# A change to a kernel

A Trainium2 kernel in raw Bass. Each change is traced through the code before it is run; then its result is given, and at the end why.

## The inputs

From the reference program:

~~~python
D_MODEL = 1024
BATCH = 1
SEQ = 512
DEPTH = 1
N_GROUPS = 4
GROUP_WIDTH = D_MODEL // N_GROUPS
HEAD_DIM = 64
GROUP_HEADS = GROUP_WIDTH // HEAD_DIM
CONV_CH = GROUP_WIDTH
CONV_WIDTH = 3
NSA_HEADS = GROUP_HEADS
CMP_LEN = 32
CMP_STRIDE = 16
SLC_LEN = 64
N_SLC = 16
WINDOW = 512
CMP_HIDDEN = GROUP_WIDTH
MLA_HEADS = GROUP_HEADS
Q_LORA = 3 * GROUP_WIDTH // 4
KV_LORA = GROUP_WIDTH // 2
NOPE_DIM = HEAD_DIM
ROPE_DIM = HEAD_DIM // 2
V_DIM = HEAD_DIM
ROPE_THETA = 10000.0
SB_HEADS = GROUP_HEADS
N_BUCKETS = 32
MAX_DISTANCE = 128
D_FF = 4 * D_MODEL
Q_BLOCK = 128
EPS = 1e-6
A_SIZES = [CONV_CH] * 3
NSA_SIZES = [NSA_HEADS * HEAD_DIM] + [HEAD_DIM] * 6 + [3 * NSA_HEADS]
MLA_SIZES = [Q_LORA, KV_LORA, ROPE_DIM]
SB_SIZES = [SB_HEADS * HEAD_DIM] * 3
IN_SIZES = A_SIZES + NSA_SIZES + MLA_SIZES + SB_SIZES
IN_COLS = sum(IN_SIZES)
f32 = jnp.float32
RET_HEADS = 4
RET_DK = 128
RET_DV = 256
RET_CHUNK = 128
GLA_HEADS = 4
GLA_DK = 128
GLA_DV = 256
GLA_RANK = 16
def setup_inputs(seed=0):
    out = dict(first_inputs(seed))
    for name, value in second_inputs(seed + 1).items():
        if name != "x":
            out[name + "_2"] = value
    return out
def setup_inputs(seed=0):
    import zlib
    import numpy as np
    out = dict(_drawn_inputs(seed))
    spreads = {}
    factors = {'conv_b': 3.803,
     'nsa_q_norm': 7.627,
     'nsa_k_norm': 7.966,
     'mla_q_a_norm': 5.567,
     'mla_kv_norm': 3.912,
     'mla_q_norm': 6.123,
     'mla_k_norm': 5.59,
     'norm2_w': 2.71,
     'ret_norm_w_2': 28.0,
     'ret_norm_b_2': 64.0,
     'gla_b_alpha_2': 13.322,
     'gla_norm_w_2': 27.656,
     'attn_sinks_2': 45.512,
     'rel_bias': 3.444,
     'out_norm_w': 3.502,
     'norm_mix_pre_2': 4.314,
     'norm_mix_post_2': 8.0,
     'norm_ffn_pre_2': 7.184,
     'norm_ffn_post_2': 8.0}
    for name, (base, spread) in spreads.items():
        noise = np.random.default_rng([zlib.crc32(name.encode()), seed]).standard_normal(out[name].shape)
        drawn = base * np.exp(spread * noise) if base else spread * noise
        out[name] = __import__('jax').numpy.asarray(drawn.astype(out[name].dtype))
    for name, factor in factors.items():
        out[name] = (out[name] * factor).astype(out[name].dtype)
    return out
~~~

## The kernel

This version passes the check below. Parts that the changes do not touch are left out, as marked.

~~~python
from contextlib import ExitStack
import numpy as np
import concourse.bass as bass
from concourse import mybir
ALU = mybir.AluOpType
ACT = mybir.ActivationFunctionType
F32 = mybir.dt.float32
F32R = mybir.dt.float32r
AX = mybir.AxisListType.X
P = 128
T = 512
N_TAB = 2 * T
NT = T // P
D = 1024
KD = D // P
# ... lines 16 to 20 left out
NH = 4
HD = 64
N_BUCKETS = 32
QKD = 96
F1 = 4 * D // P
HALF1 = F1 // 2
F2 = 2816 // P
HALF2 = F2 // 2
# ... lines 29 to 34 stand in the diff
    at = 0
# ... lines 36 to 44 left out
SWA_HEAD = [[(2 * (c // 4) + hf) * 4 + c % 4 for hf in range(2)] for c in range(8)]
IN_PARTS = ("cq", "n2", "pre", "fpre") + tuple(("ret", h) for h in range(1, 4)) + tuple(("gla", h) for h in range(4))
def plan():
    order, slots = [], {}
    def lin(name, kind, n_slots, *args):
        slots[name] = (sum(n for _, n in slots.values()), n_slots)
        order.append((kind, name) + args)
    def fm(name, src="h"):
        lin(name, "fm", 1, src)
    def together(names, src="h"):
# ... lines 55 to 60 left out
    def quarters(name, src="h"):
        def quarter(k):
            if k == 0:
                held.extend(together([name], src))
            order.append(held[0](k, k + 2))
            if k + 2 == KD:
                order.extend(held[1])
# ... lines 68 to 73 left out
    def attention(pairs, lags=(0, 1, 2, 3)):
# ... lines 75 to 82 left out
        for i, step in enumerate(main):
# ... lines 84 to 92 left out
        for step in filler[n:]:
            put(step)
    def put(step):
        if callable(step):
            step()
        else:
            order.append(step)
    def F(name, src="h"):
        return lambda: fm(name, src)
    def run(steps):
        for step in steps:
            put(step)
# ... lines 105 to 161 left out
    _, ends = together([("wout", c) for c in range(4)])
# ... lines 163 to 171 left out
    for step in [step for step in order if step[0] == "sb_scores"]:
        at = order.index(step)
# ... lines 174 to 178 left out
    def behind(step, moved):
        for m in moved:
            order.remove(m)
        at = order.index(step) + 1
# ... lines 183 to 186 left out
    behind(("att_norm", halves("mla", 1, 1)), [("att_norm", halves("mla", 1, 2))])
# ... lines 188 to 196 stand in the diff
            steps += whole(("br", b, m), "o")
# ... lines 198 to 232 left out
    for c, at in ((1, 0), (2, 3), (3, 5), (4, 8), (5, 10), (6, 13), (7, 15)):
# ... lines 234 to 264 left out
    _, ends = together([first, freed, kept, late])
# ... lines 266 to 272 left out
    for half in range(2):
# ... lines 274 to 280 left out
ORDER, SLOTS = plan()
N_SLOTS = sum(n for _, n in SLOTS.values())
WHOLE = [SLOTS[s[1]][0] for s in ORDER if s[0] == "cmp_up"]
EXTRA, FOURTH, LATE = SLOTS[("fg", 0, 0)][0], SLOTS[("wout", 3)][0], SLOTS[("fu", 0, 1)][0]
EARLY = {("wout2", 3): EXTRA, ("wout2", 5): LATE}
# ... lines 286 to 295 stand in the diff
HALVED = {name for step in ORDER if step[0] == "fmk" and step[-1] == "left" for name in step[1]}
LAST_USE = {}
for n, step in enumerate(ORDER):
    if step[0] in ("tm", "cmp_up") or step[0] == "fm" and step[1] not in TOGETHER:
        LAST_USE[SLOTS[step[1]][0]] = n
# ... lines 301 to 306 stand in the diff
SOFT_AHEAD, SOFT_LEAD = {}, 6
CONV_AT = {SLOTS[("ab", c)][0] + 2: c for c in range(2)}
LAST_MLA = max(n for n, step in enumerate(ORDER) if step[0] == "att_scores" and step[1][0][0] == "mla")
for n, step in enumerate(ORDER):
# ... lines 311 to 321 left out
U_WEIGHT = {"n1": "norm1", "n2": "norm2", "pre_u": "pre", "fpre": "fpre"}
SEMAPHORES = """x_in0 x_in1 x_in2 x_in3 x_back ones_set r_cols mask_in mixer_in kv_in ksw_in kr_in kr_turn kr_again mla_w zeros table_out sq_pe const_in wqb_in misc_in late_in alibi_in alibi_s bias_in y_out
# ... lines 324 to 330 stand in the diff
        self.at = {}
        self.n = {}
        self.sem = {}
    def did(self, name, *key, by=1):
        self.n[name] = self.n.get(name, 0) + by
        assert (name, key) not in self.at, (name, key)
        self.at[(name, key)] = self.n[name]
        return self.sem[name], by
    def after(self, name, *key):
        v = self.at.get((name, key)) or self.known.get((name, key))
        assert v or not self.known, (name, key)
        return self.sem[name], v or 1
# ... lines 343 to 346 left out
def _program(ctx, nc, a, known):
    C = Counts(known)
# ... lines 349 to 355 stand in the diff
    for b in range(8):
        for what in ("bank_full", "bank_free"):
            C.sem[f"{what}{b}"] = ctx.enter_context(nc.semaphore(f"{what}{b}"))
    def sb(name, shape, dt=F32):
        return ctx.enter_context(nc.sbuf_tensor(name, shape, dt))
    bank = [ctx.enter_context(nc.psum_tensor(f"bank{b}", [P, 512], F32)) for b in range(8)]
    x_sb = sb("x_sb", [P, KD, T])
    h_hi, h_lo = sb("h_hi", [P, KD, T], F32R), sb("h_lo", [P, KD, T], F32R)
    w_raw = sb("w_raw", [P, RAW, 1024])
    w_ring = [sb(name, [P, SPL, 1024], F32R) for name in ("w_hi_t", "w_lo_t")]
# ... lines 366 to 372 left out
    with nc.sbuf_tensor("sq_parts", [P, 3, T], F32R) as sq_r:
# ... lines 374 to 377 left out
    tmp = sb("tmp", [P, 2, T])
# ... lines 379 to 381 left out
    u2_lo05 = sb("u2_lo05", [P, 6, T], F32R)
    r_h = sb("r_h", [P, T])
    area = ExitStack()
    def sa(name, shape, dt=F32):
        return area.enter_context(nc.sbuf_tensor(name, shape, dt))
# ... lines 387 to 432 left out
    def sn(name, shape, dt=F32):
        return nsa.enter_context(nc.sbuf_tensor(name, shape, dt))
# ... lines 435 to 453 left out
    nsa.close()
    part.close()
# ... lines 456 to 464 stand in the diff
    sig = sa("sig", [P, 2, T])
    mixers = ExitStack()
    o_hl = [mixers.enter_context(nc.sbuf_tensor(n, [P, KD, T], F32R)) for n in ("o_hi", "o_lo")]
    inner = ExitStack()
    def si(name, shape, dt=F32):
        return inner.enter_context(nc.sbuf_tensor(name, shape, dt))
# ... lines 471 to 475 left out
    def sg(name, shape, dt=F32):
        return fp.enter_context(nc.sbuf_tensor(name, shape, dt))
# ... lines 478 to 503 left out
    mixers.enter_context(nc.sbuf_tensor("up to w_late", [P, KD, T], F32))
    w_late = mixers.enter_context(nc.sbuf_tensor("w_late", [P, 2, 1024], F32R))
    mixers.close()
    w_hi, w_lo = [[t[:, r] for r in range(SPL)] + [w_extra[:, n], w_fourth[:, n], w_late[:, n]] for n, t in enumerate(w_ring)]
# ... lines 508 to 511 left out
# ... lines 512 to 531 stand in the diff
    def ps(name):
        return bank[tenants[name][0]]
    slot_done = {}
# ... lines 535 to 569 left out
    for step in ORDER:
# ... lines 571 to 576 left out
    for step in ORDER:
# ... lines 578 to 584 left out
        if key in UNNORMED:
            return r_h[0:parts, 0:cols]
        return rstd_t[0:(P if key[0] == "mk" else parts), ring_at[key] % 3, 0:cols]
    def h_free(eng, key):
        last = None
        for step in ORDER[:ORDER.index(("u_half", key, 0, 0) if key == "fpre" else ("u", key, 0))]:
            if step[0] == "fm" and step[2] == "h":
# ... lines 592 to 598 stand in the diff
            eng.wait_ge(*evacuated(w[1]))
        elif w[0] == "ev":
            eng.wait_ge(*after(w[1], *w[2:]))
        else:
            eng.wait_ge(C.sem[f"x_in{w[1]}"], 16)
# ... lines 604 to 627 left out
        pb, lo = HD * hf, max(0, qt - 1)
# ... lines 629 to 656 left out
    SB_OFF = [0, 512, 896, 1152]
    sb_order = [(2 * s[1] + hf, s[2]) for s in ORDER if s[0] == "sb_scores" for hf in range(2)]
# ... lines 659 to 681 stand in the diff
            return pe.matmul(out, lhs, rhs, start=start, stop=stop, **kw)
        def mm3(out, wh, wl, xh, xl, start, stop, **kw):
            mm(out, wh, xh, start, False, **kw)
            mm(out, wh, xl, False, False, **kw)
            return mm(out, wl, xh, False, stop, **kw)
# ... lines 687 to 690 left out
        def slot_free(i, ins=None, name=None):
# ... lines 692 to 772 left out
        for step in ORDER:
# ... lines 774 to 890 left out
            elif stage == "tm":
# ... lines 892 to 898 left out
                for t in range(NT):
                    for kk in range(per):
                        k = s * per + kk
                        x_chunk_ready("h", name, k)
                        wsl = slice(kk * (1024 // per), kk * (1024 // per) + cols)
                        ts = slice(t * P, (t + 1) * P)
                        wh, wl = w_hi[RING[i]][:, wsl], w_lo[RING[i]][:, wsl]
# ... lines 906 to 911 left out
                if s == ns - 1:
# ... lines 913 to 918 stand in the diff
                hh, hl = hid1 if name[0] == "down1" else hid2
                nm = (name[0], name[1], o)
# ... lines 921 to 924 left out
                for k in range(nk):
                    g = o * nk + k
                    i = i0 + g // 8
# ... lines 928 to 934 stand in the diff
                    if k == nk - 1:
                        fill(nm, last)
# ... lines 937 to 1200 left out
                    fill(("last", c), mm(ps(("last", c))[:, 0:T // 2], ident[:], f_acc[:, c, halves_t[1]], False, True))
# ... lines 1202 to 1217 left out
    def _(act):
# ... lines 1219 to 1229 left out
        def chain(ins):
            ins.then_inc(C.sem["s_chain"], 1)
            C.n["s_chain"] = C.n.get("s_chain", 0) + 1
            act.wait_ge(C.sem["s_chain"], C.n["s_chain"])
# ... lines 1234 to 1269 left out
            act.activation(f_acc[:, KD - 1, halves_t[hf]], ps(last_f + (hf,))[:, 0:T // 2], ACT.Copy).then_inc(*did("last_c", hf))
# ... lines 1271 to 1286 left out
        def norm(key):
# ... lines 1288 to 1325 left out
            act.activation(rstd(key), ps(("ms", key))[0:rows, 0:cols], ACT.Ln, scale=scale,
                           bias=small[0:rows, e, 6:7]).then_inc(*release(("ms", key)))
# ... lines 1328 to 1331 left out
        def distance_bias(c):
# ... lines 1333 to 1345 stand in the diff
                key = step[1]
                act.wait_ge(*after("sq_v", key, len(norms[key][0]) - 1))
                act.activation(sum_high(key), sq_sum[:], ACT.Copy).then_inc(*did("sq_hi", key))
# ... lines 1349 to 1351 left out
                act.dma_start(a["table"][:, 0:N_TAB], tab).then_inc(C.sem["table_out"], 16)
# ... lines 1353 to 1407 left out
                    act.activation(sig[:, n % 2], ps(name)[:], ACT.Sigmoid).then_inc(*did("gate_s", name))
# ... lines 1409 to 1616 left out
                    act.activation(x_sb[:, c, halves_t[1]], ps(("last", c))[:, 0:T // 2], ACT.Copy).then_inc(*did("last_x", c))
# ... lines 1618 to 1629 left out
    def _(dve):
        def chain(ins):
            ins.then_inc(C.sem["v_chain"], 1)
            C.n["v_chain"] = C.n.get("v_chain", 0) + 1
            dve.wait_ge(C.sem["v_chain"], C.n["v_chain"])
        def own(name, *key):
            dve.wait_ge(*after(name, *key))
        def split(t, hi, lo, *event):
            chain(dve.tensor_copy(hi, t))
            dve.tensor_tensor(lo, t, hi.bitcast(F32), ALU.subtract).then_inc(*did(*event))
            own(*event)
        def squares(key, c):
            srcs, parts, cols, *_ = norms[key]
            if 0 < c < KD - (key not in IN_PARTS):
# ... lines 1644 to 1652 left out
                dve.tensor_tensor(sq_sum[0:parts, 0:cols], b[0] if c == 1 else sq_sum[0:parts, 0:cols], b[1],
                                  ALU.add).then_inc(*did("sq_v", key, c))
        def scaled(key, dst, src, w, parts=P):
            return dve.scalar_tensor_tensor(out=dst, in0=src, scalar=w, in1=rstd(key), op0=ALU.mult, op1=ALU.mult)
        def hidden_low(half, c):
            own("hid_s", ("up1", half, c))
# ... lines 1659 to 1664 stand in the diff
        dve.memset(ones[:], 1.0).then_inc(*did("ones_set"))
        chain(dve.memset(ones64[:], 0.0))
# ... lines 1667 to 1671 left out
        dve.wait_ge(*after("first_hi"))
        dve.tensor_tensor(w_lo[0][:, 512:1024], w_raw[:, 0, 512:1024], w_hi[0].bitcast(F32)[:, 512:1024],
                          ALU.subtract).then_inc(*did("first_lo"))
# ... lines 1675 to 1681 stand in the diff
                   .then_inc(*did("sq_lo", key))
# ... lines 1683 to 1855 left out
            elif stage == "tm" and step[2][0] == "rv":
# ... lines 1857 to 1859 left out
                for t in range(NT):
# ... lines 1861 to 1867 left out
                    ins.then_inc(*release((name, t)))
            elif stage == "tm":
                last_h = (step[2], NT - 1)
# ... lines 1871 to 1878 stand in the diff
                if name[0] == "down1" or name[1] == 1:
                    dst = x_sb[:, o] if name[0] == "down1" else f_acc[:, o]
                    if nm[0] == "down2":
                        dve.wait_ge(*evacuated(("down2", 0, o)))
                    dve.tensor_tensor(dst, ps(nm)[:], dst, ALU.add).then_inc(*release(nm))
                else:
                    dve.tensor_copy(f_acc[:, o], ps(nm)[:]).then_inc(*release(nm))
            elif stage == "cmp_x":
# ... lines 1887 to 1891 left out
                cols = slice(512 * kv, 512 * kv + 512)
                t = cmp_x[:, cols].rearrange("p (j n) -> p j n", n=32)
                chain(dve.memset(cmp_x[:, cols], 0.0))
                for half in range(2):
                    ins = dve.tensor_tensor(t[:, 8 * half:8 * half + 8, 0:N_CMP],
# ... lines 1897 to 1900 left out
            elif stage == "nsa_apply" and step[1] == "ksw":
                own("rstd", "ksw")
                rs = rstd("ksw")
                for dst, p0 in ((kw_d, HD), (ks_d, 0)):
                    ins = dve.scalar_tensor_tensor(out=dst[p0:p0 + HD], in0=ks_d[p0:p0 + HD], scalar=col("nsa_k", 1)[p0:p0 + HD],
# ... lines 1906 to 2170 left out
                dve.tensor_tensor(kf[:, h % 2], kf[:, h % 2], g_ed[:], ALU.mult).then_inc(*did("gla_v", "kd", h))
# ... lines 2172 to 2232 left out
    def _(pool):
# ... lines 2234 to 2246 left out
        def soft_parts(pair, kt):
            w = T - kt * P
            for h in (2 * pair, 2 * pair + 1):
                sp = sb_s[:, sb_order.index((h, kt)) % 2, 0:w]
                hi, lo = [half[:, h % 2, SB_OFF[kt]:SB_OFF[kt] + w] for half in (sb_hi, sb_lo)]
                pool.wait_ge(*evacuated(("z", h, kt)))
                if h >= 2 and kt == NT - 1:
                    pool.wait_ge(*full(("r", h - 2, 0)))
# ... lines 2255 to 2261 stand in the diff
                    soft_parts(*tile)
                conv(CONV_AT[i])
# ... lines 2264 to 2270 stand in the diff
                pool.wait_ge(*full(("br", 2, KD - 1)))
            elif i == FOURTH:
                pool.wait_ge(*full(("sc", ("mla", NH - 1, NT - 1))))
            elif i in BEHIND:
# ... lines 2275 to 2292 stand in the diff
                pool.wait_ge(*after("last_t", hf, c))
                pool.tensor_tensor(x_sb[:, c, side], x_sb[:, c, side], f_acc[:, c, side], ALU.add)\
                    .then_inc(*did("last_sum", hf, c))
    @block.sync
    def _(sp):
# ... lines 2298 to 2301 left out
        def bias_rows():
            sp.wait_ge(C.sem["table_out"], 16)
            t, row = a["table"].tensor, 640 + 1024
            for h in range(NH):
                first = h * row + T - CMP_LEN + 1 - CMP_STRIDE * (N_CMP - 1)
                sp.dma_start(cb_t[h * N_CMP:(h + 1) * N_CMP],
                             bass.AP(tensor=t, offset=first, ap=[[CMP_STRIDE, N_CMP], [1, T]])).then_inc(C.sem["bias_in"], 16)
# ... lines 2309 to 2315 stand in the diff
            loads.remove(moved)
            loads.insert(1 + next(n for n, step in enumerate(loads) if step[1] == ahead), moved)
# ... lines 2318 to 2324 stand in the diff
                    if i in WHOLE:
                        u = WHOLE.index(i)
                        if u >= NW:
                            sp.wait_ge(*slot_done[WHOLE[u - NW]])
# ... lines 2329 to 2340 stand in the diff
                    sp.dma_start(rb[p0:p0 + N_BUCKETS, :], a["rel_bias"]).then_inc(C.sem["misc_in"], 16)
            elif stage == "fm" and name == "cqr":
                for t, src in ((w2k[:], "w2k"), (w2v[:], "w2v"), (ident[:], "ident"), (flip4, "flip4"),
                               (rope_c[:], "rope_c"), (rope_s[:], "rope_s")):
                    sp.dma_start(t, a[src]).then_inc(C.sem["mixer_in"], 16)
# ... lines 2346 to 2421 left out
    blocks = w.reshape(nk, P, KD, P).transpose(2, 0, 1, 3).reshape(KD * nk, P, P)
    return blocks.reshape(-1, 8, P, P).transpose(0, 2, 1, 3).reshape(-1, P, 1024)
def _weights(v):
    w1 = v["w_in"][0]
    sizes = [256] * 3 + [256] + [64] * 6 + [12] + [192, 128, 32] + [256] * 3
    at = np.concatenate([[0], np.cumsum(sizes)])
# ... lines 2428 to 2431 left out
    slot = {"kvc": one(np.concatenate([kc, vc], 1)), "ksw": one(np.concatenate([ks, kw], 1)),
# ... lines 2433 to 2441 left out
    for c, s in enumerate(_fm(v["w_out"][0])):
        slot[("wout", c)] = s
    for half in range(2):
# ... lines 2445 to 2450 stand in the diff
    at = np.concatenate([[0], np.cumsum(sizes)])
    rq, rk, rv, rg, gq, gk, gv, gg, ga, sq, sk, sv, gate = [w2[:, at[i]:at[i + 1]] for i in range(len(sizes))]
# ... lines 2453 to 2462 left out
    pairs = [h for c in SWA_HEAD for h in c]
# ... lines 2464 to 2479 left out
    for half in range(2):
# ... lines 2481 to 2489 left out
    return np.concatenate([of(name, n) for name, (_, n) in SLOTS.items()])
def _params(v):
    f = v["x"].dtype
    cols = lambda w: np.pad(w, (0, -len(w) % P)).reshape(-1, P).T
# ... lines 2494 to 2507 left out
    return np.ascontiguousarray(np.concatenate(parts, axis=1).astype(f))
# ... lines 2509 to 2528 left out
    a["table"] = nc.dram_tensor("table", (NH, 640 + 1024), F32, kind="Internal").ap()
# ... lines 2530 to 2542 left out
~~~

## The check

Each version is built for the chip and then run in the instruction-level simulator with its race detector on. The run must end, and the outputs must be finite and agree with the reference within bounds. A version can fail by a data race, a semaphore race, a deadlock, NaN or inf, wrong values, a read of memory that it has not written, or a refusal by the build. The simulator fills memory that was never written with NaN and refuses most reads of bytes that still belong to an earlier tile.

## Change 1, to the kernel above

~~~diff
--- before.py
+++ after.py
@@ -29,6 +29,7 @@
 GC = 64
 NGC = T // GC
 RAW = 3
+N_ALONE = 8
 SPL = 3
 PCOL = {}
 def _columns():
@@ -188,9 +189,19 @@
     behind(("att_pv", halves("mla", 1, 0)), [("att_scores", halves("mla", 1, 3)), ("y_out", 0)])
     behind(("att_turn", halves("mla", 1, 1)), [("sq", ("y", 1), 0), ("sq", ("y", 1), 1)])
     for half in range(2):
-        for c in range(half == 0, HALF1):
+        alone = range(1, N_ALONE) if half == 0 else ()
+        for c in alone:
+            if c == N_ALONE - 1:
+                run([("st_pre", ("pair", 0, N_ALONE)), ("st_x",)])
             fm(("up1", half, c))
+            run([("st_" + what,) for what, at in (("norm", 2), ("sum", 3), ("split", 4)) if c == at])
+        if half == 0:
+            put(("st_x_rest",))
+        for c in range(N_ALONE * (half == 0), HALF1, 2):
+            lin(("pair", half, c), "pair", 2)
         down(("down1", half), HALF1, "pre")
+        if half == 0:
+            order.insert(len(order) - 1, ("st_pre", ("pair", 1, 0)))
     def branch(b, after_gates=(), whole=lambda name, src="h": [F(name, src)]):
         steps = whole(("gate", b, 0)) + whole(("gate", b, 1)) + list(after_gates)
         for m in range(KD):
@@ -286,10 +297,49 @@
 SPLIT = [i for i in range(N_SLOTS) if i not in WHOLE and i not in EARLY.values()]
 for name, early in EARLY.items():
     SPLIT.insert(SPLIT.index(SLOTS[name][0]), early)
-RINGED = [i for i in SPLIT if i not in (EXTRA, FOURTH, LATE)]
-RING = {i: n % SPL for n, i in enumerate(RINGED)}
+PAIRS = {SLOTS[step[1]][0]: step[1] for step in ORDER if step[0] == "pair"}
+PAIR_LIST = list(PAIRS.values())
+PHASES = {pre[1]: [p for p in PAIR_LIST if p[1] == pre[1][1]] for pre in ORDER if pre[0] == "st_pre"}
+PHASE_OF = {p: pre for pre, pairs in PHASES.items() for p in pairs}
+PAIRED = {(p[1], p[2] + e) for p in PAIR_LIST for e in range(2)}
+RING, BEHIND = {}, {}
+def place_weights():
+    on, at = [(0, None)] * (2 * SPL), 0
+    for n, i in enumerate(SPLIT):
+        if i in (EXTRA, FOURTH, LATE) or i - 1 in PAIRS:
+            continue
+        units = [(PAIRS[i], m) for m in range(7)] if i in PAIRS else [i]
+        size = 1 if i in PAIRS else 2
+        for m, unit in enumerate(units):
+            at = (at + at % size) % (2 * SPL)
+            before = max(on[at:at + size], key=lambda x: x[0])[1]
+            if before is not None:
+                BEHIND[unit] = before
+            RING[unit] = at // size
+            on[at:at + size] = [(8 * n + m + 1, unit)] * size
+            at = (at + size) % (2 * SPL)
+place_weights()
 RING[EXTRA], RING[FOURTH], RING[LATE] = SPL, SPL + 1, SPL + 2
-BEHIND = {i: RINGED[n - SPL] for n, i in enumerate(RINGED) if n >= SPL}
+RAW_AT, RAW_USE, RAW_BEHIND = {}, {}, {}
+def place_raw():
+    free, users = list(range(RAW)), [[] for _ in range(RAW + 1)]
+    for i in SPLIT:
+        paired = i in PAIRS or i - 1 in PAIRS
+        if paired and RAW not in free:
+            free.insert(0, RAW)
+        elif not paired and RAW in free:
+            free.remove(RAW)
+        b = free.pop(0)
+        free.append(b)
+        if users[b]:
+            RAW_BEHIND[i] = users[b][-1]
+        users[b].append(i)
+        RAW_AT[i], RAW_USE[i] = b, len(users[b])
+place_raw()
+PAIR_SLOT, done = {}, None
+for i in SPLIT:
+    done = PAIRS.get(i, done)
+    PAIR_SLOT[i] = done
 NW = 3
 TOGETHER = {name for step in ORDER if step[0] == "fmk" for name in step[1]}
 IN_PIECES = range(SLOTS["cqr"][0], SLOTS[("fu", 0, 1)][0] + 1)
@@ -301,6 +351,8 @@
     elif step[0] == "fmk" and step[4] == KD:
         for name in step[1]:
             LAST_USE[SLOTS[name][0]] = n
+    elif step[0] == "pair":
+        LAST_USE.update({(step[1], m): n for m in range(7)})
     elif step[0] == "down":
         for g in range(step[3] * step[2], (step[3] + 1) * step[2]):
             LAST_USE[SLOTS[step[1]][0] + g // 8] = n
@@ -324,7 +376,8 @@
 w_hi wa_hi w_lo slot_used v_chain s_chain sq_s sq_v rstd rstd_used ms_lo
 h_t h_hi hy_hi u_hi h_ready x_pool p_chain bias_v bcast_v gate_v nsa_v sq_hi sq_lo cmpx cmp_s cmp_v att_l att_n att_exp att_p att_tr att_done
 lora mla_k mla_q mla_rot sb_sp sb_r sb_lo sb_exp sb_a sb_pe conv_y y_ready p_conv hid_s hid x_ready ret_a ret_done sil
-o_ready o_hi m_ready gla_v gla_s gla_kd gla_st gla_a gla_done gla_t prod gate_s merged merged_hl q_s swa_neg swa_m swa_n swa_s swa_p swa_done ft lo_t table last_t last_x last_sum last_f last_r last_c first_hi first_lo""".split()
+o_ready o_hi m_ready gla_v gla_s gla_kd gla_st gla_a gla_done gla_t prod gate_s merged merged_hl q_s swa_neg swa_m swa_n swa_s swa_p swa_done ft lo_t table last_t last_x last_sum last_f last_r last_c first_hi first_lo
+st_h st_t st_xhi st_xlo st_s st_hi st_lo st_pe st_u2 st_q st_c22 hid_p""".split()
 class Counts:
     def __init__(self, known):
         self.known = known
@@ -349,7 +402,7 @@
     did, after = C.did, C.after
     for name in SEMAPHORES:
         C.sem[name] = ctx.enter_context(nc.semaphore(name))
-    for s in range(RAW):
+    for s in range(RAW + 1):
         C.sem[f"w_landed{s}"] = ctx.enter_context(nc.semaphore(f"w_landed{s}"))
     for s in range(NW):
         C.sem[f"u_landed{s}"] = ctx.enter_context(nc.semaphore(f"u_landed{s}"))
@@ -456,9 +509,14 @@
     w_fourth = sp_("w_fourth", [P, 2, 1024], F32R)
     part.close()
     area.close()
+    pairing = ExitStack()
+    x_norm, x_sums = [[pairing.enter_context(nc.sbuf_tensor(n, [P, k, T], F32)) for n, k in
+                       (("up to " + name, N_ALONE), (name, HALF1 - N_ALONE))][1] for name in ("x_norm", "x_sums")]
+    pairing.close()
     hid1 = [area.enter_context(nc.sbuf_tensor(n, [P, HALF1, T], F32R)) for n in ("hid1_hi", "hid1_lo")]
     r1 = sa("r1", [P, 2, T])
     u2_hi, u2_lo67 = sa("u2_hi", [P, KD, T], F32R), sa("u2_lo67", [P, 2, T], F32R)
+    w_more = sa("w_more", [P, 1024])
     u2_lo = [u2_lo05[:, c] for c in range(6)] + [u2_lo67[:, c] for c in range(2)]
     area.close()
     merged = sa("merged_t", [P, KD, T])
@@ -512,20 +570,57 @@
     inner.close()
     area.close()
     halves_t = [slice(0, T // 2), slice(T // 2, T)]
+    LEFT, RIGHT = halves_t
     last_f = ("down2", 1, KD - 1)
     chunks_of = lambda hi, lo: ([hi[:, c] for c in range(KD)], [lo[:, c] for c in range(KD)])
     lin_src = {"h": chunks_of(h_hi, h_lo), "o": chunks_of(*o_hl), "m": chunks_of(*m_hl)}
     u_of = {key: lin_src["h"] for key in UNNORMED}
     u_of["n2"] = u_of["pre_u"] = ([u2_hi[:, c] for c in range(KD)], u2_lo)
+    def raw(i):
+        return w_more[:] if RAW_AT[i] == RAW else w_raw[:, RAW_AT[i]]
+    def landed(i):
+        return C.sem[f"w_landed{RAW_AT[i]}"], 16 * RAW_USE[i]
+    def quarter(name, m):
+        at = RING[(name, m)]
+        half = slice(at % 2 * 512, at % 2 * 512 + 512)
+        return w_ring[0][:, at // 2, half], w_ring[1][:, at // 2, half]
+    Q_S2, Q_S1, Q_W11, Q_S3, Q_W12, Q_S4, Q_W22 = range(7)
+    Q_OF_S = {1: Q_S1, 2: Q_S2, 3: Q_S3, 4: Q_S4}
+    s_bank, s_free = {}, {}
+    def s_of(name, s):
+        return s_bank[(name[1], s)][:]
+    in_rows = lambda t: t.rearrange("p a (b n) -> p (a b) n", b=2)
+    t_hl = [[in_rows(t[:, 2 * n:2 * n + 2]) for n in range(4)] for t in (h_hi, h_lo)]
+    h_norm = x_norm
+    t_sum = [in_rows(x_sums[:, 2 * n:2 * n + 2]) for n in range(4)]
+    T1, T2, T3, T4 = range(4)
+    u2_t, q_t, p6_t = [tmp[:, n // 2, halves_t[n % 2]] for n in range(3)]
+    def x_quarter(k, which):
+        if which in (T1, T2, T3, T4):
+            return t_hl[0][which][:, k], t_hl[1][which][:, k]
+        c0, side = which
+        return u2_hi[:, c0 + k, side], u2_lo[c0 + k][:, side]
+    X11, X21, X22 = (0, LEFT), (4, LEFT), (4, RIGHT)
+    X_OF = {Q_S2: T2, Q_S1: T1, Q_W11: X11, Q_S3: T3, Q_W12: X21, Q_S4: X22, Q_W22: T4}
+    BANK_OF = {Q_S2: "b", Q_S1: "c", Q_W11: "a", Q_S3: "d", Q_W12: "a", Q_S4: "c", Q_W22: "d"}
+    def pair_before(name):
+        n = PAIR_LIST.index(name)
+        return PAIR_LIST[n - 1] if n else None
+    def r1_free(eng, name, e):
+        old = pair_before(name)
+        if old is not None:
+            eng.wait_ge(*after("hid_p", old[1], old[2] + e))
+        else:
+            eng.wait_ge(*after("hid", "down1", 0, N_ALONE - 2 + e))
     def col(name, c=0, n=1, parts=P):
         return par[0:parts, PCOL[name] + c:PCOL[name] + c + n]
     tenants = {}
-    n_tenants = [0] * 8
+    n_tenants, n_full = [0] * 8, [0] * 8
     def full(name):
-        b, k = tenants[name]
+        b, _, k = tenants[name]
         return C.sem[f"bank_full{b}"], k + 1
     def evacuated(name):
-        b, k = tenants[name]
+        b, k, _ = tenants[name]
         return C.sem[f"bank_free{b}"], k + 1
     def release(name):
         return C.sem[f"bank_free{tenants[name][0]}"], 1
@@ -592,7 +687,11 @@
                 last = step[1]
             elif step[0] == "tm":
                 last = (step[2], NT - 1)
-        if last is not None:
+            elif step[0] == "pair":
+                last = step[1]
+        if last in PAIR_LIST:
+            eng.wait_ge(*after("st_pe", last, 6))
+        elif last is not None:
             eng.wait_ge(*full(last))
     def wait_src(eng, w):
         if w[0] == "bank":
@@ -659,23 +758,26 @@
     block = ctx.enter_context(nc.Block())
     @block.tensor
     def _(pe):
-        filled = list(range(8))
+        filled, summed = list(range(8)), {}
         def take(name):
             b = filled.pop(0)
             if n_tenants[b]:
                 pe.wait_ge(C.sem[f"bank_free{b}"], n_tenants[b])
-            tenants[name] = (b, n_tenants[b])
+            if b in summed:
+                pe.wait_ge(*summed.pop(b))
+            tenants[name] = (b, n_tenants[b], n_full[b])
             n_tenants[b] += 1
             return bank[b]
         def fill(name, ins, keep=False):
             b = tenants[name][0]
             ins.then_inc(C.sem[f"bank_full{b}"], 1)
+            n_full[b] += 1
             if not keep:
                 filled.append(b)
         def take_over(name, old):
             b = tenants[old][0]
             pe.wait_ge(C.sem[f"bank_free{b}"], n_tenants[b])
-            tenants[name] = (b, n_tenants[b])
+            tenants[name] = (b, n_tenants[b], n_full[b])
             n_tenants[b] += 1
             return bank[b]
         def mm(out, lhs, rhs, start, stop, **kw):
@@ -913,6 +1015,38 @@
                     slot_free(i, name=(name, NT - 1))
                 else:
                     slot_free(i, last)
+            elif stage == "st_pre":
+                for k in range(1, 5):
+                    b = filled.pop(0)
+                    s_bank[(step[1][1], k)] = bank[b]
+                    s_free[(step[1][1], k)] = (C.sem[f"bank_free{b}"], n_tenants[b]), b
+            elif stage == "pair":
+                name = step[1]
+                for m in range(7):
+                    x, spot = X_OF[m], (name, BANK_OF[m])
+                    out = (take(spot) if m < 4 else ps(spot))[:, 0:T // 2]
+                    pe.wait_ge(*after("st_lo" if m in (Q_S1, Q_S2, Q_S3, Q_S4) else "w_lo", name, m))
+                    if m == Q_W12:
+                        pe.wait_ge(*after("st_u2", name))
+                    elif m == Q_S4:
+                        pe.wait_ge(*after("st_q", name))
+                    elif m == Q_W22:
+                        pe.wait_ge(*after("st_c22", name))
+                    if name == PAIR_LIST[0]:
+                        pe.wait_ge(*after("st_xlo", x[0] and 1 + (x[1] == RIGHT) if isinstance(x, tuple) else ("t", x)))
+                    wh, wl = quarter(name, m)
+                    for k in range(4):
+                        wsl = slice(k * P, (k + 1) * P)
+                        xh, xl = x_quarter(k, x)
+                        last = mm3(out, wh[:, wsl], wl[:, wsl], xh, xl, k == 0 and m < 4, k == 3, skip_group_check=True)
+                    last.then_inc(*did("st_pe", name, m))
+                    slot_done[(name, m)] = after("st_pe", name, m)
+                filled.extend(tenants[(name, b)][0] for b in "bcad")
+                if name == PHASES[PHASE_OF[name]][-1]:
+                    for k in range(1, 5):
+                        b = s_free[(name[1], k)][1]
+                        summed[b] = after("st_lo", name, Q_S4)
+                        filled.append(b)
             elif stage == "down":
                 _, name, nk, o = step
                 i0 = SLOTS[name][0]
@@ -928,7 +1062,10 @@
                     if g % 8 == 0:
                         slot_ready(i)
                     if o == 0:
-                        pe.wait_ge(*after("hid", name[0], name[1], k))
+                        if name[0] == "down1" and (name[1], k) in PAIRED:
+                            pe.wait_ge(*after("hid_p", name[1], k))
+                        else:
+                            pe.wait_ge(*after("hid", name[0], name[1], k))
                     wsl = slice(g % 8 * P, g % 8 * P + P)
                     last = mm3(out[:], w_hi[RING[i]][:, wsl], w_lo[RING[i]][:, wsl], hh[:, k], hl[:, k],
                                k == 0, k == nk - 1)
@@ -1333,13 +1470,64 @@
             for k in (2 * c, 2 * c + 1):
                 act.activation(alibi[:, k], alibi[:, 15], ACT.Copy, scale=float(SWA_SLOPE[SWA_HEAD[c][k % 2]]))\
                    .then_inc(*did("alibi_s", k))
+        def sum_hi(name, s):
+            m = Q_OF_S[s]
+            act.wait_ge(*after("st_s", name, {1: 2, 2: 4, 3: 3, 4: 4}[s]))
+            act.wait_ge(*slot_done[BEHIND[(name, m)]])
+            act.activation(quarter(name, m)[0], s_of(name, s), ACT.Copy).then_inc(*did("st_hi", name, m))
+        def pair_left(name):
+            r1_free(act, name, 0)
+            act.wait_ge(*after("st_pe", name, Q_W12))
+            act.activation(r1[:, 0, LEFT], ps((name, "a"))[:, 0:T // 2], ACT.Relu).then_inc(*release((name, "a")))
+            act.wait_ge(*evacuated((name, "c")))
+            chain(act.activation(r1[:, 0, RIGHT], r1[:, 0, RIGHT], ACT.Relu))
+            act.wait_ge(*evacuated((name, "a")))
+            chain(act.activation(r1[:, 0], r1[:, 0], ACT.Square))
+            act.activation(hid1[0][:, name[2]], r1[:, 0], ACT.Copy).then_inc(*did("hid_s", ("up1", name[1], name[2])))
+        def pair_right(name):
+            act.wait_ge(*evacuated((name, "d")))
+            chain(act.activation(r1[:, 1], r1[:, 1], ACT.Relu))
+            chain(act.activation(r1[:, 1], r1[:, 1], ACT.Square))
+            act.activation(hid1[0][:, name[2] + 1], r1[:, 1], ACT.Copy)\
+               .then_inc(*did("hid_s", ("up1", name[1], name[2] + 1)))
+        def pair_p6(name):
+            old = pair_before(name)
+            if old is not None:
+                act.wait_ge(*after("st_u2", old))
+            act.wait_ge(*after("st_pe", name, Q_S2))
+            act.activation(p6_t, ps((name, "b"))[:, 0:T // 2], ACT.Copy).then_inc(*release((name, "b")))
+        def pair_phase(pairs):
+            sum_hi(pairs[0], 4)
+            for old, new in zip(pairs, pairs[1:]):
+                pair_p6(old)
+                sum_hi(new, 2)
+                sum_hi(new, 1)
+                sum_hi(new, 3)
+                pair_left(old)
+                sum_hi(new, 4)
+                pair_right(old)
+            pair_p6(pairs[-1])
+            pair_left(pairs[-1])
+            pair_right(pairs[-1])
         for at, step in enumerate(ORDER):
             stage = step[0]
             for i in HI_AT.get(at, ()):
-                n = SPLIT.index(i)
-                act.wait_ge(C.sem[f"w_landed{n % RAW}"], 16 * (n // RAW + 1))
+                act.wait_ge(*landed(i))
                 act.wait_ge(*slot_done[BEHIND[i]])
-                act.activation(w_hi[RING[i]], w_raw[:, n % RAW], ACT.Copy).then_inc(*did("wa_hi", i))
+                act.activation(w_hi[RING[i]], raw(i), ACT.Copy).then_inc(*did("wa_hi", i))
+            if stage == "st_split":
+                for t in (T1, T2, T3, T4):
+                    act.wait_ge(*after("st_t", t))
+                    act.activation(t_hl[0][t], t_sum[t], ACT.Copy).then_inc(*did("st_xhi", ("t", t)))
+            elif stage == "st_x":
+                act.wait_ge(*full(("up1", 0, N_ALONE - 1)))
+                for n, (c0, side) in enumerate((X11, X21, X22)):
+                    act.activation(u2_hi[:, c0:c0 + 4, side], h_norm[:, c0:c0 + 4, side], ACT.Copy).then_inc(*did("st_xhi", n))
+            elif stage == "st_pre":
+                for s in (2, 1, 3):
+                    sum_hi(step[1], s)
+            elif stage == "pair" and PHASES[PHASE_OF[step[1]]][0] == step[1]:
+                pair_phase(PHASES[PHASE_OF[step[1]]])
             if stage == "norm":
                 norm(step[1])
             elif stage == "sq_parts":
@@ -1659,6 +1847,86 @@
             dve.tensor_tensor(hid1[1][:, c], r1[:, (half * HALF1 + c) % 2], hid1[0][:, c].bitcast(F32), ALU.subtract)\
                .then_inc(*did("hid", "down1", half, c))
             own("hid", "down1", half, c)
+        def sums(name):
+            b = SLOTS[name][0]
+            w11, w12 = raw(b + 1)[:, 0:512], raw(b + 1)[:, 512:1024]
+            w21, w22 = raw(b)[:, 0:512], raw(b)[:, 512:1024]
+            for s in (1, 2, 3, 4):
+                if s == 1:
+                    dve.wait_ge(*landed(b))
+                elif s == 2:
+                    dve.wait_ge(*landed(b + 1))
+                    own("st_s", name, 1)
+                elif s == 3:
+                    own("st_s", name, 2)
+                if name in PHASES:
+                    value = s_free[(name[1], s)][0]
+                    if value[1]:
+                        dve.wait_ge(*value)
+                else:
+                    own("st_lo", pair_before(name), Q_OF_S[s])
+                to = s_of(name, s)
+                if s == 1:
+                    ins = dve.tensor_tensor(to, w21, w22, ALU.add)
+                elif s == 2:
+                    ins = dve.tensor_tensor(to, s_of(name, 1), w11, ALU.subtract)
+                elif s == 3:
+                    ins = dve.tensor_tensor(to, w22, s_of(name, 2), ALU.subtract)
+                else:
+                    ins = dve.tensor_tensor(to, w12, s_of(name, 2), ALU.subtract)
+                ins.then_inc(*did("st_s", name, s))
+        def sum_lo(name, s):
+            m = Q_OF_S[s]
+            own("st_hi", name, m)
+            hi, lo = quarter(name, m)
+            dve.tensor_tensor(lo, s_of(name, s), hi.bitcast(F32), ALU.subtract).then_inc(*did("st_lo", name, m))
+        def pair_bank(name, b):
+            return ps((name, b))[:, 0:T // 2]
+        def pair_inner(name):
+            dve.wait_ge(*after("st_pe", name, Q_W11))
+            dve.wait_ge(*evacuated((name, "b")))
+            dve.tensor_tensor(u2_t, pair_bank(name, "a"), p6_t, ALU.add).then_inc(*did("st_u2", name))
+            own("st_u2", name)
+            dve.tensor_tensor(q_t, u2_t, pair_bank(name, "c"), ALU.add).then_inc(*did("st_q", name))
+        def pair_c22(name):
+            r1_free(dve, name, 1)
+            dve.wait_ge(*after("st_pe", name, Q_S3))
+            own("st_q", name)
+            dve.tensor_tensor(r1[:, 1, RIGHT], q_t, pair_bank(name, "d"), ALU.add).then_inc(*did("st_c22", name))
+        def pair_c12(name):
+            r1_free(dve, name, 0)
+            dve.wait_ge(*after("st_pe", name, Q_S4))
+            dve.tensor_tensor(r1[:, 0, RIGHT], u2_t, pair_bank(name, "c"), ALU.add).then_inc(*release((name, "c")))
+        def pair_c21(name):
+            dve.wait_ge(*after("st_pe", name, Q_W22))
+            dve.tensor_tensor(r1[:, 1, LEFT], u2_t, pair_bank(name, "d"), ALU.add).then_inc(*release((name, "d")))
+            dve.wait_ge(*evacuated((name, "d")))
+        def pair_phase(pairs):
+            if pairs[0] == PAIR_LIST[0]:
+                hidden_low(0, N_ALONE - 1)
+            sum_lo(pairs[0], 4)
+            for old, new in zip(pairs, pairs[1:]):
+                sums(new)
+                sum_lo(new, 2)
+                pair_inner(old)
+                sum_lo(new, 1)
+                pair_c22(old)
+                sum_lo(new, 3)
+                pair_c12(old)
+                pair_c21(old)
+                sum_lo(new, 4)
+            pair_inner(pairs[-1])
+            pair_c22(pairs[-1])
+            pair_c12(pairs[-1])
+            pair_c21(pairs[-1])
+        def x_lo(n):
+            c0, side = (X11, X21, X22)[n]
+            own("st_xhi", n)
+            blocks = [(0, 4, u2_lo05[:, 0:4])] if c0 == 0 else [(4, 6, u2_lo05[:, 4:6]), (6, 8, u2_lo67[:])]
+            for k0, k1, lo in blocks:
+                ins = dve.tensor_tensor(lo[:, :, side], h_norm[:, k0:k1, side], u2_hi[:, k0:k1, side].bitcast(F32),
+                                        ALU.subtract)
+            ins.then_inc(*did("st_xlo", n))
         for i, v in enumerate(EPS_VAL):
             ins = dve.memset(small[:, i, 6:7], v)
         ins.then_inc(*did("table", "eps"))
@@ -1675,7 +1943,33 @@
         last_h = None
         for step in ORDER:
             stage = step[0]
-            if stage == "sq_parts":
+            if stage == "st_norm":
+                for c in range(KD):
+                    scaled("n2", h_norm[:, c], x_sb[:, c], col("norm2", c)).then_inc(*did("st_h", c))
+            elif stage == "st_sum":
+                own("st_h", KD - 1)
+                x11, x12, x21, x22 = [h_norm[:, c0:c0 + 4, side] for c0 in (0, 4) for side in (LEFT, RIGHT)]
+                for t, a0, a1 in ((T1, x12, x11), (T3, x22, x12), (T2, x22, t_sum[T1]), (T4, x21, t_sum[T2])):
+                    if t in (T2, T4):
+                        own("st_t", {T2: T1, T4: T2}[t])
+                    dve.tensor_tensor(t_sum[t], a0, a1, ALU.subtract).then_inc(*did("st_t", t))
+            elif stage == "st_split":
+                for t in (T1, T2, T3, T4):
+                    own("st_xhi", ("t", t))
+                    dve.tensor_tensor(t_hl[1][t], t_sum[t], t_hl[0][t].bitcast(F32), ALU.subtract).then_inc(*did("st_xlo", ("t", t)))
+            elif stage == "st_pre":
+                sums(step[1])
+                for s in (2, 1, 3):
+                    sum_lo(step[1], s)
+            elif stage == "st_x":
+                x_lo(0)
+            elif stage == "st_x_rest":
+                x_lo(1)
+                x_lo(2)
+            elif stage == "pair":
+                if PHASES[PHASE_OF[step[1]]][0] == step[1]:
+                    pair_phase(PHASES[PHASE_OF[step[1]]])
+            elif stage == "sq_parts":
                 key = step[1]
                 own("sq_hi", key)
                 dve.tensor_tensor(sq_r[:, 2], sq_sum[:], sum_high(key).bitcast(F32), ALU.subtract)\
@@ -1871,8 +2165,6 @@
             elif stage == "down":
                 _, name, nk, o = step
                 nm = (name[0], name[1], o)
-                if nm[0] == "down1" and o == 0:
-                    hidden_low(name[1], HALF1 - 1)
                 if name[0] == "down2" and o == KD - 1:
                     continue
                 dve.wait_ge(*full(nm))
@@ -2255,7 +2547,41 @@
                 pool.tensor_scalar(hi, sp, 1.0, 0.0, ALU.mult, ALU.add).then_inc(*did("sb_sp", h, kt))
                 pool.wait_ge(*after("sb_sp", h, kt))
                 pool.tensor_tensor(lo, sp, hi.bitcast(F32), ALU.subtract).then_inc(*did("sb_lo", h, kt))
+        def raw_quarter(name, m):
+            b = SLOTS[name][0]
+            i, c0 = {Q_W11: (b + 1, 0), Q_W12: (b + 1, 512), Q_W22: (b, 512)}[m]
+            src = raw(i)[:, c0:c0 + 512]
+            hi, lo = quarter(name, m)
+            pool.wait_ge(*landed(i))
+            pool.wait_ge(*slot_done[BEHIND[(name, m)]])
+            pool.tensor_scalar(hi, src, 1.0, 0.0, ALU.mult, ALU.add).then_inc(*did("w_hi", name, m))
+            pool.wait_ge(*after("w_hi", name, m))
+            for k in range(0, 512, 256):
+                ins = pool.tensor_tensor(lo[:, k:k + 256], src[:, k:k + 256], hi.bitcast(F32)[:, k:k + 256], ALU.subtract)
+            ins.then_inc(*did("w_lo", name, m))
+        def hidden_low(name, e):
+            c = name[2] + e
+            pool.wait_ge(*after("hid_s", ("up1", name[1], c)))
+            for k in range(0, T, 256):
+                ins = pool.tensor_tensor(hid1[1][:, c, k:k + 256], r1[:, e, k:k + 256],
+                                         hid1[0][:, c, k:k + 256].bitcast(F32), ALU.subtract)
+            ins.then_inc(*did("hid_p", name[1], c))
+        since = 0
         for n, i in enumerate(SPLIT):
+            if i in PAIRS:
+                name = PAIRS[i]
+                old = None if name in PHASES else pair_before(name)
+                raw_quarter(name, Q_W11)
+                raw_quarter(name, Q_W12)
+                if old is not None:
+                    hidden_low(old, 0)
+                raw_quarter(name, Q_W22)
+                if old is not None:
+                    hidden_low(old, 1)
+                since = 0
+                continue
+            if i - 1 in PAIRS:
+                continue
             tiles = SOFT_AHEAD.get(i, [])
             if i in CONV_AT:
                 for tile in tiles[:1]:
@@ -2264,7 +2590,7 @@
                 tiles = tiles[1:]
             for tile in tiles:
                 soft_parts(*tile)
-            pool.wait_ge(C.sem[f"w_landed{n % RAW}"], 16 * (n // RAW + 1))
+            pool.wait_ge(*landed(i))
             if i == EXTRA:
                 pool.wait_ge(*full(("swa_o", KD - 1)))
             elif i == LATE:
@@ -2275,18 +2601,21 @@
                 pool.wait_ge(*slot_done[BEHIND[i]])
             if i == SLOTS[("fg", 0, 2)][0]:
                 pool.wait_ge(*after("h_ready", "fpre", KD - 1))
-            hi, lo, raw = w_hi[RING[i]], w_lo[RING[i]], w_raw[:, n % RAW]
+            hi, lo, src = w_hi[RING[i]], w_lo[RING[i]], raw(i)
             if i in ACT_HI:
                 pool.wait_ge(*after("wa_hi", i))
             else:
                 cols = 512 if n == 0 else 1024
-                pool.tensor_scalar(hi[:, 0:cols], raw[:, 0:cols], 1.0, 0.0, ALU.mult, ALU.add).then_inc(*did("w_hi", i))
+                pool.tensor_scalar(hi[:, 0:cols], src[:, 0:cols], 1.0, 0.0, ALU.mult, ALU.add).then_inc(*did("w_hi", i))
                 pool.wait_ge(*after("w_hi", i))
             size = 256 if n == 0 or i in IN_PIECES else 1024
             for k in range(0, cols if n == 0 else 1024, size):
                 piece = slice(k, k + size)
-                ins = pool.tensor_tensor(lo[:, piece], raw[:, piece], hi.bitcast(F32)[:, piece], ALU.subtract)
+                ins = pool.tensor_tensor(lo[:, piece], src[:, piece], hi.bitcast(F32)[:, piece], ALU.subtract)
             ins.then_inc(*did("w_lo", i))
+            since += 1
+            if n and PAIR_SLOT[i] is not None and since in (2, 3):
+                hidden_low(PAIR_SLOT[i], since - 2)
         for hf, chunks in enumerate((range(KD - 2), range(N_PE, KD - 1))):
             side = halves_t[hf]
             for c in chunks:
@@ -2309,7 +2638,7 @@
             for h in range(NH):
                 sp.dma_start(toep[:, h], bass.AP(tensor=t, offset=h * row + T - P + 1, ap=[[1, P], [1, T]]))\
                   .then_inc(C.sem["bias_in"], 16)
-        loads = [step for step in ORDER if step[0] in ("fm", "tm", "cmp_up", "out_end", "down")]
+        loads = [step for step in ORDER if step[0] in ("fm", "tm", "cmp_up", "out_end", "down", "pair")]
         for slot, ahead in ((("cmp", 0, 3), "sq1"), (("cmp", 1, 0), ("cmp", 0, 3)), (("cmp", 1, 1), "sk0"),
                             (("cmp", 1, 2), "sk1"), (("cmp", 1, 3), ("v1", "s", 0))):
             moved = next(step for step in loads if step[1] == slot)
@@ -2318,7 +2647,7 @@
         for step in loads:
             stage = step[0]
             name = step[1]
-            if stage in ("fm", "tm", "cmp_up", "out_end") or (stage == "down" and step[3] == 0):
+            if stage in ("fm", "tm", "cmp_up", "out_end", "pair") or (stage == "down" and step[3] == 0):
                 first, count = SLOTS[name]
                 early = [EARLY[name]] if name in EARLY else []
                 for i in early + [i for i in range(first, first + count) if i not in EARLY.values()]:
@@ -2329,12 +2658,19 @@
                         sp.dma_start(u_raw[u % NW], a["w"][i]).then_inc(C.sem[f"u_landed{u % NW}"], 16)
                         continue
                     n = SPLIT.index(i)
-                    if n >= RAW:
-                        sp.wait_ge(*after("w_lo", SPLIT[n - RAW]))
+                    old = RAW_BEHIND.get(i)
+                    if old in PAIRS:
+                        sp.wait_ge(*after("st_s", PAIRS[old], 3))
+                        sp.wait_ge(*after("w_lo", PAIRS[old], Q_W22))
+                    elif old is not None and old - 1 in PAIRS:
+                        sp.wait_ge(*after("st_s", PAIRS[old - 1], 4))
+                        sp.wait_ge(*after("w_lo", PAIRS[old - 1], Q_W12))
+                    elif old is not None:
+                        sp.wait_ge(*after("w_lo", old))
                     if n == RAW:
                         sp.wait_ge(*after("first_lo"))
                     if n >= FIRST_LOADS:
-                        sp.dma_start(w_raw[:, n % RAW], a["w"][i]).then_inc(C.sem[f"w_landed{n % RAW}"], 16)
+                        sp.dma_start(raw(i), a["w"][i]).then_inc(landed(i)[0], 16)
             if stage == "fm" and name == "cq0":
                 for p0, c0 in ((0, 0), (HD, T)):
                     sp.dma_start(onehot[p0:p0 + N_BUCKETS + 1], a["onehot"][:, c0:c0 + T]).then_inc(C.sem["misc_in"], 16)
@@ -2445,6 +2781,8 @@
         for c in range(HALF1):
             g = half * HALF1 + c
             slot[("up1", half, c)] = one(v["ffn_w1"][0][:, g * P:(g + 1) * P])
+            if ("pair", half, c - 1) in SLOTS:
+                slot[("pair", half, c - 1)] = np.stack([slot[("up1", half, c)], slot[("up1", half, c - 1)]])
         slot[("down1", half)] = _down(v["ffn_w2"][0][half * HALF1 * P:(half + 1) * HALF1 * P])
     w2 = v["w_in_2"][0]
     sizes = [512, 512, 1024, 1024, 512, 512, 1024, 1024, 16, 1024, 256, 256, 3072]
~~~

### Trace

1. The diff in order.
- `plan`: `up1` chunks 1..7 of half 0 stay single. `st_*` steps go between them. `("pair", half, c)` takes two weight slots each, c = 8..14 and then 0..14. `st_pre` for half 1 precedes the last `down1` step.
- `place_weights`, `place_raw`: ring of six half slots; a fourth raw buffer `w_more` for pairs only.
- New semaphores `st_*`, `hid_p`, `w_landed3`.
- `x_norm`, `x_sums` overlay `hid1`.
- Tenants carry a fill count; `h_free` knows pairs.
- PE, ACT, DVE and Pool get pair code; SP gets new raw waits; the host stacks pair weights.

2. Algebra. Slot b holds chunk c+1, so `w21`, `w22` come from `raw(b)`; slot b+1 holds `w11`, `w12`. s1=w21+w22, s2=s1-w11, s3=w22-s2=w11-w21, s4=w12-s2. T1=x12-x11, T3=x22-x12, T2=x22-T1, T4=x21-T2. Bank b is S2·T2, bank a W11·X11 then +W12·X21, c S1·T1 then +S4·X22, d S3·T3 then +W22·T4. With u2=W11X11+S2T2: C11=a; C12=u2+c; C21=u2+d; C22=u2+S1T1+S3T3 from `q_t` plus the early d. These are Winograd's seven products, with T4's sign reversed to turn a subtraction into an addition. Values agree.

3. Do the accumulations survive the `has_written` bits? Only k==0 with m<4 starts; m≥4 goes on in the same 256 columns, and no other group opens in those banks meanwhile. By the Trainium skill's PSUM page a stop changes nothing, and a synchronised mid-group read is allowed. Synchronised: W12 waits `st_u2`, S4 waits `st_q`, W22 waits `st_c22`, each raised by the DVE read of that bank. Bank b is read by ACT and released. No collision.

4. PSUM operands on DVE. At most one PSUM tensor input is legal. s1 has two SBUF inputs; s2, s3, s4 have one PSUM; `pair_inner` uses `p6_t`, an SBUF copy, against bank a. Legal. Pool touches only `raw`, the ring, `r1`, `hid1`: SBUF.

5. Sum banks. ACT reads s1 only after `st_s` 2, s2 after `st_s` 4, s3 after 3, s4 after 4, so DVE's own rereads are over. `sum_lo` waits `st_hi`; the next pair's overwrite waits `st_lo`. Does `st_pre` for half 1 pop a bank still in `summed`? After phase 0 `filled` is b,c,a,d,s1..s4; seven down outputs take b..s3, so `st_pre` pops s4 and three down banks. DVE, which writes it next, already waited `st_hi` for S4, and after its own read of it waited on its later `st_u2` in `pair_inner`. `summed` is rewritten at the phase's end. Output o=7 then takes one of the four left and returns it, and the pair takes four. Enough banks.

6. Tenant counts. `full` now uses `n_full[b]` at take, `evacuated` the tenancy. Pair tenancies add to `n_tenants` with one release each (b, a by ACT; c, d by DVE) and no fill. Counts stay in step.

7. Ring by hand. Unit u=7p+m stands behind u-6: new m0 behind old m1, m1 behind m2, m2 behind m3, m3 behind m4, m4 behind m5, m5 behind m6, m6 behind its own m0. Four pairs make 28 halves, eight make 56, both even, so `at//2` stays aligned for full slots. A full slot takes the later of the two occupants, and PE completes matmuls in order.

8. Deadlock in a middle trip (old, new). ACT: p6(old), S2, S1, S3 of new (old m1, m2, m4), left(old), S4 (old m6), right(old). DVE: sums(new), lo2, inner(old), lo1, c22(old), lo3, c12, c21, lo4. Old m4 needs `st_u2`, issued before lo3. Old m5 needs `st_q` and old `st_lo` S4, from the preceding trip. Old m6 needs c22, issued earlier, and Pool's W22. Pool's W22(old) follows `hidden_low(older, 0)`, fed by ACT's left(older), the previous trip. c22(old) needs `hid_p` of older+1, after Pool's W22(old), which waits old m0. No cycle.

9. Phase ends. `st_pre` for half 1: S3 (m3) stands behind down slot 14, used by o=7. DVE stands before its o=7 evacuation, but PE's o=7 needs only a bank evacuated earlier and weights from Pool. If ACT makes slot 14's high part, its place follows slot 11's last use, o=5; the lines filling `HI_AT` are left out. The first `st_pre` has m3 behind `up1` 6, already issued. Pool's last-pair `hidden_low` comes at the second and third following slots, whose halves stand behind pair units only. No cycle is printed.

10. Raw buffers. Reuse of slot b waits s3 and W22; of slot b+1 waits s4 and W12: all readers covered. `w_more`'s first load has no `RAW_BEHIND`, but SP reaches it after the load of `up1` 7, which waited on `w_lo` of about `up1` 4, itself behind `up1` 1's matmuls, so behind the whole mixer's output. Older tenants of those bytes sit in left-out lines.

11. Overlay. `x_norm` is `hid1_hi` chunks 8..15, `x_sums` `hid1_lo` 8..15. ACT writes chunk 8 after `st_pe` W12, which waited `st_xlo` 1; the X11 readers are finished. Could chunk 12 be written under `x_lo(2)`? It reads chunks 4..7 of `h_norm`, but pair 12 comes two pairs later and pair 8's S4 waited `st_xlo` 2. Index check: X11 gives 0, X21 gives 1, X22 gives 2. `u2_hi` is overwritten only after `full(("up1", 0, 7))`.

12. `st_split` overwrites `h_hi`, `h_lo` while `up1` 5..7 remain. `u_of["n2"]` is `u2`, and the `st_x` wait matches singles reading `u2`; the line choosing the source is left out. `st_norm` has no printed wait for `rstd`, but DVE has passed `up1` 0..2 by then.

13. Removed `hidden_low(name[1], HALF1 - 1)`: chunk 7 is done at the first `pair_phase`; chunks of pairs are Pool's, and PE's down waits `hid_p` for them. `r1` parity 6→0, 7→1 matches `r1_free`. `tmp` reuse: `p6_t` waits the old `st_u2`; `u2_t` is rewritten after `evacuated` d.

14. `w_more` adds 4 KiB inside `area`, to the layout with `hid1`; the total cannot be formed.

15. Forecast: no fault follows from the printed lines. The riskiest new access is the overlay of `h_norm` under `hid1_hi`, closed by PE's `st_xlo` wait. Left-out lines for `HI_AT`, the `n2` source and the space total keep some doubt.

Verdict before the run: it passes the check (chance of passing: 77 in 100).

### Result

The version passed the check. It also gave the right result on a Trainium2 chip.

## Why change 1 passed

A near version failed with a data race:

~~~text
PsumBankConflict: PSUM bank conflict (core 0): DVE READ(bank5) and the earlier Activation READ(bank5) both use PSUM bank 5, partitions 0-31, and nothing orders them: the earlier instruction is Activation instruction #303 and engine DVE is only synchronized with Activation instructions through #300.
Prior Instruction I-10809 : ACT Activation wait:S[bank_full2]>=24 out=[dt.float32r@w_hi_t_set:[[3072, 128], [1, 512]]] in=[dt.float32@bank5_set:[[512, 128], [1, 512]], 0, 1, 0] func=ActivationFunctionType.Copy  update:S[st_hi]++1
[cut]
~~~

From that version to this one:

~~~diff
--- before.py
+++ after.py
@@ -1473,5 +1473,5 @@
         def sum_hi(name, s):
             m = Q_OF_S[s]
-            act.wait_ge(*after("st_s", name, s))
+            act.wait_ge(*after("st_s", name, {1: 2, 2: 4, 3: 3, 4: 4}[s]))
             act.wait_ge(*slot_done[BEHIND[(name, m)]])
             act.activation(quarter(name, m)[0], s_of(name, s), ACT.Copy).then_inc(*did("st_hi", name, m))
@@ -1848,9 +1848,9 @@
                .then_inc(*did("hid", "down1", half, c))
             own("hid", "down1", half, c)
-        def sums(name, ss):
+        def sums(name):
             b = SLOTS[name][0]
             w11, w12 = raw(b + 1)[:, 0:512], raw(b + 1)[:, 512:1024]
             w21, w22 = raw(b)[:, 0:512], raw(b)[:, 512:1024]
-            for s in ss:
+            for s in (1, 2, 3, 4):
                 if s == 1:
                     dve.wait_ge(*landed(b))
@@ -1864,4 +1864,6 @@
                     if value[1]:
                         dve.wait_ge(*value)
+                else:
+                    own("st_lo", pair_before(name), Q_OF_S[s])
                 to = s_of(name, s)
                 if s == 1:
@@ -1905,9 +1907,8 @@
             sum_lo(pairs[0], 4)
             for old, new in zip(pairs, pairs[1:]):
-                sums(new, (1, 2, 3))
+                sums(new)
                 sum_lo(new, 2)
                 pair_inner(old)
                 sum_lo(new, 1)
-                sums(new, (4,))
                 pair_c22(old)
                 sum_lo(new, 3)
@@ -1958,5 +1959,5 @@
                     dve.tensor_tensor(t_hl[1][t], t_sum[t], t_hl[0][t].bitcast(F32), ALU.subtract).then_inc(*did("st_xlo", ("t", t)))
             elif stage == "st_pre":
-                sums(step[1], (1, 2, 3, 4))
+                sums(step[1])
                 for s in (2, 1, 3):
                     sum_lo(step[1], s)
~~~

The near version broke at the sum banks. `sums` writes s2 to PSUM and reads it again for s3 and s4, while ACT copies the same bank in `sum_hi`. The skill's PSUM page counts two reads by different engines on one bank and quadrant as a collision; the message applies that rule.

The near version waited on `after("st_s", name, s)`, so ACT could copy s2 once it was written. The message names ACT I-10809, a Copy from `bank5` into `w_hi_t` that raises `st_hi`, which is `sum_hi`, against a DVE read. It does not name the sum. By the printed code it can only be s2: s1's only other reader finishes before ACT's S2 wait passes, ahead of its S1 copy, and neither s3 nor s4 has another DVE reader before `st_hi`.

Now `{1: 2, 2: 4, 3: 3, 4: 4}` holds ACT until DVE's last reread: s1 by s2, s2 by s4. The return reads are held by `own("st_hi", name, m)` in `sum_lo`.

That wait alone would stop the near version's loop, which issued `sums(new, (4,))` after `sum_lo(new, 2)`: DVE would wait for ACT, and ACT for s4 (not run). `sums(new)` now issues all four first.

The trace in hindsight. The forecast was right. Step 5 decided it: "s2 after `st_s` 4" is the wait whose weaker form raced. Step 8 lists `sums(new)` before lo2, which makes that wait reachable, though it does not say so. Steps 9, 10, 12 and 14 leaned on left-out lines: the `HI_AT` places, older tenants of the `w_more` bytes, the `n2` source and the space total. The pass settles the build's space and the simulator's view of the others; the chip's right result is separate evidence. Step 15 called the overlay the riskiest access, while the near version broke at the sum banks, which step 5 had closed.

To carry over. When one engine rereads a PSUM bank to form later values and another engine copies the same bank, check that each reread and the copy are ordered: either the copy waits for the reread and not only for the write, and that reread is issued before the first engine waits on the copy, or the reread waits for the copy, as in `sum_lo`.
